# A change to a kernel

A Trainium2 kernel in Tile for eight cores. Each change is traced through the code before it is run; then its result is given, and at the end why.

## The inputs

From the reference program:

~~~python
D_MODEL = 1024
BATCH = 1
SEQ = 1024
DEPTH = 1
CHUNK = 64
N_META = 16
D_MIX = D_MODEL
D_LRU = D_MIX // 2
D_ATT = D_MIX - D_LRU
N_ATT_HEADS = 4
ATT_VDIM = D_ATT // N_ATT_HEADS
ATT_QKDIM = ATT_VDIM // 2
D_QK = N_ATT_HEADS * 2 * ATT_QKDIM
ROT_DIM = ATT_QKDIM // 4
ROPE_THETA = 500000.0
N_LRU_BLOCKS = 8
LRU_BLOCK = D_LRU // N_LRU_BLOCKS
CONV_W = 4
LRU_C = 8.0
Q_BLOCK = 128
EPS = 1e-6
SUBLN_EPS = 1e-5
D_IN = 2 * D_QK + D_ATT + D_ATT + D_LRU + D_LRU
kernel_name = "hybrid_diffattn_rglru_meta_chunk_causal"
_first_inputs = setup_float32
_narrow_inputs = setup_float32
~~~

## The kernel

This version passes the check below.

~~~python
import numpy as np
import concourse.bass as bass
import concourse.tile as tile
from concourse import mybir
from concourse.libnrt import PhysicalAddress, get_dma_mask_from_physical, logical_to_physical_core_id
AF = mybir.ActivationFunctionType
OP = mybir.AluOpType
AX = mybir.AxisListType
BF = mybir.dt.bfloat16
F32 = mybir.dt.float32
EIGHT = ("core_a", "core_b", "hbm")
LAM_INIT = 0.2
EPS = 1e-6
SUBLN_EPS = 1e-5
T = 1040
H = 528
BIG = -1.0e30
def input_shard_spec():
    return {
        "x": (None, EIGHT, None),
        "conv_w": (None, None, EIGHT),
        "conv_b": (None, EIGHT),
        "w_rgate": (None, EIGHT, None, None),
        "b_rgate": (None, EIGHT),
        "w_igate": (None, EIGHT, None, None),
        "b_igate": (None, EIGHT),
        "lru_L": (None, EIGHT),
    }
def _bf16(a):
    import ml_dtypes
    return np.ascontiguousarray(np.asarray(a, np.float32).astype(ml_dtypes.bfloat16))
def _consts():
    c = np.zeros((128, 256), np.float32)
    c[:, 0:128] = np.eye(128)
    for b in (0, 64):
        for i in range(8):
            c[b + i + 8, 128 + b + i] = -1.0
            c[b + i, 128 + b + i + 8] = 1.0
    return c
def _mask_rows():
    m = np.zeros((32, T + 1024), np.float32)
    m[0, 0:T] = 1.0
    for j in range(8):
        m[1 + j, 16 + 128 * j + 64:16 + 128 * j + 128] = BIG
        m[1 + j, T + 128 * j:T + 128 * j + 64] = 1.0
    return m
def _rope_rows():
    pos = np.arange(T, dtype=np.float32)
    inv = np.power(np.float32(500000.0), -np.arange(0, 16, 2, dtype=np.float32) / np.float32(16))
    ang = pos[:, None] * inv[None, :].astype(np.float32)
    cos, sin = np.cos(ang).T, np.sin(ang).T
    return np.stack([np.concatenate([cos, cos]), np.concatenate([sin, sin])], axis=1)
def kernel(tc, ins, outs):
    nc = tc.nc
    groups = [list(range(8))]
    pid = nc.partition_id()
    head = pid // 2
    par = pid % 2
    cst = nc.inline_tensor(_bf16(_consts()), name="cst_tab")
    mask_d = nc.inline_tensor(_bf16(_mask_rows()), name="mask_tab")
    rope_d = nc.inline_tensor(_bf16(_rope_rows()), name="rope_tab")
    fac_d = nc.inline_tensor(np.array([[1.0, 0.0], [0.0, 1.0]], np.float32), name="fac_tab")
    x, out = ins["x"], outs[0]
    w_in, w_out = ins["w_in"], ins["w_out"]
    PE, ACT, DVE, POOL = mybir.EngineType.PE, mybir.EngineType.Activation, mybir.EngineType.DVE, mybir.EngineType.Pool
    with tc.sbuf_pool(name="sb", bufs=1) as sb, \
         tc.psum_pool(name="ps", bufs=1) as ps, \
         nc.allow_non_contiguous_dma(reason="small vectors"):
        order = tc.manual_schedule(engines={PE, ACT, DVE, POOL})
        order.__enter__()
        def S(shape, dt, name, bufs=None):
            if bufs is None:
                return sb.tile(shape, dt, name=name)
            return sb.tile(shape, dt, name=name, tag=name, bufs=bufs)
        def big(shape=(128, 1024), dt=F32):
            return ps.tile(list(shape), dt, name="big", tag="big", bufs=2)
        def gen(shape, dt=F32):
            return ps.tile(list(shape), dt, name="gen", tag="gen", bufs=4)
        x_nat = S([128, 1024], BF, "x_nat")
        nc.sync.dma_start(out=x_nat[:, 0:256], in_=x[0, :, 0:256])
        nw8 = S([8, 128], BF, "nw8")
        nc.sync.dma_start(out=nw8[:], in_=ins["norm_w"][0, :].rearrange("(k p) -> k p", p=128))
        nc.sync.dma_start(out=x_nat[:, 256:1024], in_=x[0, :, 256:1024])
        cc = S([128, 256], BF, "cc")
        ident, perm = cc[:, 0:128], cc[:, 128:256]
        ones = S([128, 128], BF, "ones")
        nc.gpsimd.memset(ones[:], 1.0)
        nc.gpsimd.affine_select(out=ident, in_=ones[:], pattern=[[1, 128]], compare_op=OP.is_equal, fill=0.0, base=0, channel_multiplier=-1)
        nc.scalar.preload_act_table_set("natural_log_exp_and_others")
        w3 = w_in[0, :, :].rearrange("(k p) c -> p k c", p=128)
        wl = S([128, 8, 128], BF, "wl")
        wqk = S([128, 8, 128], BF, "wqk")
        for ks_ in (slice(0, 4), slice(4, 8)):
            for b, (w, c) in enumerate(((wl, 2048), (wl, 2560), (wqk, 0), (wqk, 512))):
                e = nc.scalar if w is wl and ks_.start == 0 else nc.sync
                e.dma_start(out=w[:, ks_, 64 * (b % 2):64 * (b % 2) + 64], in_=w3[:, ks_, bass.ds(pid * 64 + c, 64)])
        xm = S([16, 1024], BF, "xm")
        nc.gpsimd.dma_start(out=xm[:], in_=ins["meta_tokens"][:, :])
        nwb = S([16, 1024], BF, "nwb")
        nc.gpsimd.dma_start(out=nwb[:], in_=ins["norm_w"][0:1, :].to_broadcast([16, 1024]))
        va = S([128, 8, 130], BF, "va")
        vo = S([128, 4, 2, 130], BF, "vo")
        nc.gpsimd.memset(vo[:, :, :, 128:130], 1.0)
        vm = S([128, 130], BF, "vm")
        nc.gpsimd.memset(vm[:], 0.0)
        nc.gpsimd.memset(vm[0:16, 128:129], 1.0)
        kmT = S([128, 128], BF, "kmT")
        nc.gpsimd.memset(kmT[:], 0.0)
        lxb = S([128, 3 + T], BF, "lxb")
        nc.gpsimd.memset(lxb[:, 0:3], 0.0)
        sr = S([12, 2, 64], BF, "sr")
        wri = S([128, 128], BF, "wri")
        rt = S([128, 2, T], BF, "rt")
        kqT = S([128, T + 1024], BF, "kqT")
        kT, qT = kqT[:, 0:T], kqT[:, T:T + 1024]
        fab = S([128, 2], F32, "fab")
        sw = S([128, 128], BF, "sw")
        wz = S([128, 512], BF, "wz")
        nc.vector.memset(wz[:], 1.0)
        wu = big()
        def warm(n):
            for j in range(n):
                nc.tensor.matmul(wu[:, 0:512], wz[:, 0:128], wz[:], start=True, stop=True)
        warm(4)
        nc.vector.memset(rt[:, 0, :], 1.0)
        nc.vector.memset(rt[:, 1, :], 0.0)
        eps_t = S([128, 3], F32, "eps_t")
        nc.vector.memset(eps_t[:, 0:1], EPS)
        nc.vector.memset(eps_t[:, 1:2], SUBLN_EPS)
        nc.vector.memset(eps_t[:, 2:3], 1e-36)
        nmz = S([128, 8, 128], BF, "nmz")
        junk = S([128, 1024], BF, "junk")
        junk2 = S([128, 512], BF, "junk2")
        pieces = ((0, 1), (1, 2), (3, 3), (6, 2))
        where = {k0 + j: (n, j) for n, (k0, kn) in enumerate(pieces) for j in range(kn)}
        uT = [S([128, kn, 128], BF, f"uT{i}") for i, (k0, kn) in enumerate(pieces)]
        ev = [S([128, 8, kn, 128], BF, f"ev{i}") for i, (k0, kn) in enumerate(pieces)]
        pn = gen([128, 8], BF)
        nc.tensor.transpose(pn[:], nw8[:], cc[0:8, 0:8])
        nwT = S([128, 8], F32, "nwT")
        nc.vector.tensor_copy(out=nwT[:], in_=pn[:])
        for i, (k0, kn) in enumerate(pieces):
            tp = gen([128, 3, 128], BF)
            for j in range(kn):
                k = k0 + j
                nc.tensor.transpose(tp[:, j, :], x_nat[:, 128 * k:128 * k + 128], ident)
            if i == 0:
                warm(1)
            for j in range(kn):
                k = k0 + j
                if k % 2 == 0:
                    nc.vector.tensor_scalar(out=uT[i][:, j, :], in0=tp[:, j, :], scalar1=nwT[:, k:k + 1], scalar2=None, op0=OP.mult)
                else:
                    nc.scalar.activation(out=uT[i][:, j, :], in_=tp[:, j, :], func=AF.Copy, scale=nwT[:, k:k + 1])
        st = S([128, 4], F32, "st")
        nc.scalar.activation(out=junk[:, 0:512], in_=x_nat[:, 0:512], func=AF.Square, accum_out=st[:, 0:1])
        nc.vector.tensor_tensor_reduce(out=junk2[:], in0=x_nat[:, 512:1024], in1=x_nat[:, 512:1024], scale=1.0, scalar=1024.0 * EPS,
                                       op0=OP.mult, op1=OP.add, accum_out=st[:, 1:2])
        nc.vector.tensor_tensor(out=st[:, 2:3], in0=st[:, 0:1], in1=st[:, 1:2], op=OP.add)
        nc.scalar.activation(out=st[:, 3:4], in_=st[:, 2:3], func=AF.Ln, scale=1.0 / 1024)
        nc.scalar.activation(out=st[:, 3:4], in_=st[:, 3:4], func=AF.Exp, scale=-0.5)
        rs = st[:, 3:4]
        rh = S([128, 2], BF, "rh")
        nc.vector.tensor_copy(out=rh[:, 0:1], in_=rs)
        nc.vector.tensor_tensor(out=rh[:, 1:2], in0=rs, in1=rh[:, 0:1], op=OP.subtract)
        rs5 = S([128, 1], F32, "rs5")
        nc.vector.tensor_scalar(out=rs5[:], in0=rs, scalar1=0.5, scalar2=None, op0=OP.mult)
        warm(3)
        rr = S([2, 128], BF, "rr")
        ra_rs = S([2, 8, 128], BF, "ra_rs")
        on64 = S([64, 128], F32, "on64")
        nc.vector.memset(on64[:], 1.0)
        on2 = S([2, 128], BF, "on2")
        nc.vector.memset(on2[:], 1.0)
        NP = len(pieces)
        pl = big()
        pk = big()
        def proj(k):
            n, j = where[k]
            for w, p in ((wl, pl), (wqk, pk)) if k < 7 else ((wqk, pk), (wl, pl)):
                for hf in range(2):
                    nc.tensor.matmul(p[:, 512 * hf:512 * hf + 512], w[:, k, :], ev[n][:, 4 * hf:4 * hf + 4, j, :], start=(k == 0), stop=(k == 7))
        def st_rr():
            ptr = gen([2, 128], BF)
            nc.tensor.transpose(ptr[:], rh[:], ident)
            nc.vector.tensor_copy(out=rr[:], in_=ptr[:])
        with tc.collective(replica_groups=groups, shared_outs=[e[:] for e in ev] + [ra_rs[:]], sems=NP + 1) as cl:
            for i in range(NP):
                inc = cl.remote_dma_broadcast_einops(ev[i][:], uT[i][:], remote_sem=cl.sems[i], repeat="R p k t -> S p R k t")
            nc.gpsimd.dma_start(out=sr[0:4, :, :], in_=ins["conv_w"][0, :, :].unsqueeze(1).to_broadcast([4, 2, 64]))
            for i, n in enumerate(("conv_b", "b_rgate", "b_igate", "lru_L", "lambda_q1", "lambda_q2", "lambda_k1", "lambda_k2")):
                nc.gpsimd.dma_start(out=sr[4 + i:5 + i, :, :], in_=ins[n][0:1, :].unsqueeze(1).to_broadcast([1, 2, 64]))
            for i in range(NP):
                cl.wait_inc(cl.sems[i], inc, acquire=[ev[i][:]])
                if i == 0:
                    proj(0)
                    st_rr()
                    incr = cl.remote_dma_broadcast_einops(ra_rs[:], rr[:], remote_sem=cl.sems[NP], repeat="R p t -> S p R t")
            cl.wait_inc(cl.sems[NP], incr, acquire=[ra_rs[:]])
        nc.sync.dma_start(out=perm, in_=cst[:, 128:256])
        nc.sync.dma_start(out=rt[0:16, :, :], in_=rope_d[:, :, :])
        nc.sync.dma_start(out=rt[64:80, :, :], in_=rope_d[:, :, :])
        nc.sync.dma_start(out=kqT[64:96, :], in_=mask_d[:, :])
        for i, n in enumerate(("w_rgate", "w_igate")):
            nc.sync.dma_start(out=wri[:, 64 * i:64 * i + 64], in_=ins[n][0, :, :, :].to_broadcast([2, 64, 64]))
        nc.vector.memset(kqT[96:128, :], 0.0)
        nc.gpsimd.memset(nmz[:], 0.0)
        wg = S([128, 8, 512], BF, "wg")
        wo = S([128, 8, 1024], BF, "wo")
        fw = S([128, 1024], BF, "fw")
        def st_meta():
            tpm = gen([128, 8, 16], BF)
            for k in range(8):
                nc.tensor.transpose(tpm[:, k, :], um[:, 128 * k:128 * k + 128], cc[0:16, 0:16])
            umT = S([128, 8, 16], BF, "umT")
            nc.vector.tensor_copy(out=umT[:], in_=tpm[:])
            return umT
        sm0 = S([16, 2], F32, "sm0")
        nc.scalar.activation(out=junk[0:16, :], in_=xm[:], func=AF.Square, accum_out=sm0[:, 0:1])
        nc.scalar.activation(out=sm0[:, 1:2], in_=sm0[:, 0:1], func=AF.Ln, scale=1.0 / 1024, bias=eps_t[0:16, 0:1])
        nc.scalar.activation(out=sm0[:, 1:2], in_=sm0[:, 1:2], func=AF.Exp, scale=-0.5)
        um = S([16, 1024], BF, "um")
        nc.vector.scalar_tensor_tensor(out=um[:], in0=xm[:], scalar=sm0[:, 1:2], in1=nwb[:], op0=OP.mult, op1=OP.mult)
        wv = S([128, 8, 512], BF, "wv")
        for k in (0, 4):
            nc.sync.dma_start(out=wv[:, k:k + 4, :], in_=w3[:, k:k + 4, 1024:1536])
        nc.sync.dma_start(out=fab[:], in_=fac_d[bass.ds(par, 1), :].to_broadcast([128, 2]))
        nc.sync.dma_start(out=sw[:], in_=ins["subln_w"][0:1, :].to_broadcast([128, 128]))
        for k in range(1, 4):
            proj(k)
        umT = st_meta()
        proj(4)
        proj(5)
        def proj_m(w):
            pt = gen([128, 16])
            for k in range(8):
                nc.tensor.matmul(pt[:], w[:, k, :], umT[:, k, :], start=(k == 0), stop=(k == 7))
            return pt
        pm = proj_m(wl)
        nc.vector.tensor_copy(out=lxb[0:64, 3:19], in_=pm[0:64, :])
        kq0 = S([128, T], BF, "kq0")
        pm = proj_m(wqk)
        nc.vector.tensor_copy(out=kq0[:, 0:16], in_=pm[:])
        rx = [gen([128, 512]) for hf in range(2)]
        for hf in range(2):
            nc.tensor.matmul(rx[hf][:], on2[:], ra_rs[:, 4 * hf:4 * hf + 4, :], start=True, stop=True)
        rxs = S([128, 1024], F32, "rxs")
        for hf in range(2):
            nc.scalar.activation(out=rxs[:, 512 * hf:512 * hf + 512], in_=rx[hf][:], func=AF.Copy)
        proj(6)
        psr = gen([128, 12])
        nc.tensor.matmul(psr[:], sr[:].rearrange("p a c -> p (a c)"), cc[0:12, 0:12], start=True, stop=True)
        svf = S([128, 12], F32, "svf")
        nc.vector.tensor_copy(out=svf[:], in_=psr[:])
        dg = S([64, 4, 64], BF, "dg")
        def st_dg(j):
            nc.gpsimd.tensor_scalar(out=dg[:, j, :], in0=cc[0:64, 0:64], scalar1=svf[0:64, j:j + 1], scalar2=None, op0=OP.mult)
        hb = S([128, 2], F32, "hb")
        nc.vector.tensor_scalar(out=hb[:], in0=svf[:, 5:7], scalar1=0.5, scalar2=None, op0=OP.mult)
        L = svf[:, 7:8]
        spt = S([128, 8], F32, "spt")
        nc.vector.scalar_tensor_tensor(out=spt[:, 0:1], in0=L, scalar=-1.0, in1=L, op0=OP.mult, op1=OP.min)
        nc.vector.tensor_scalar(out=spt[:, 5:6], in0=L, scalar1=-1.0, scalar2=0.0, op0=OP.mult, op1=OP.max)
        st_dg(0)
        st_dg(1)
        nc.scalar.activation(out=spt[:, 1:2], in_=spt[:, 0:1], func=AF.Exp)
        nc.gpsimd.tensor_scalar(out=spt[:, 2:3], in0=spt[:, 1:2], scalar1=1.0, scalar2=None, op0=OP.add)
        st_dg(2)
        st_dg(3)
        nc.scalar.activation(out=spt[:, 3:4], in_=spt[:, 2:3], func=AF.Ln)
        lpr = S([64, 2], F32, "lpr")
        nc.vector.tensor_tensor(out=lpr[:], in0=svf[0:64, 8:10], in1=svf[0:64, 10:12], op=OP.mult)
        proj(7)
        pls = gen([128, 2])
        nc.tensor.matmul(pls[:], on64[:], lpr[:], start=True, stop=True)
        ls = S([128, 4], F32, "ls")
        nc.scalar.activation(out=ls[:, 0:2], in_=pls[:], func=AF.Exp)
        def evac(dst, o, src, hf):
            nc.vector.tensor_tensor(out=dst[:, o + 512 * hf:o + 512 * hf + 512], in0=src[:, 512 * hf:512 * hf + 512], in1=rxs[:, 512 * hf:512 * hf + 512], op=OP.mult)
        evac(kq0, 16, pk, 0)
        lraw = S([128, 1024], F32, "lraw")
        for hf in range(2):
            hs = slice(512 * hf, 512 * hf + 512)
            nc.scalar.activation(out=lraw[:, hs], in_=pl[:, hs], func=AF.Copy)
            nc.gpsimd.tensor_tensor(out=lxb[:, 19 + 512 * hf:531 + 512 * hf], in0=lraw[:, hs], in1=rxs[:, hs], op=OP.mult)
        nc.scalar.preload_act_table_set("exp_and_others")
        pv = gen([128, 4, 128])
        def st_v(ks_):
            for k in ks_:
                n, j = where[k]
                nc.tensor.matmul(pv[:].rearrange("p a b -> p (a b)"), uT[n][:, j, :], wv[:, k, :], start=(k == 0), stop=(k == 7))
            if k == 7:
                for c in range(2):
                    nc.scalar.activation(out=vo[:, :, c, 0:128], in_=pv[:], func=AF.Copy, scale=rs)
        st_v((0,))
        prm = gen([128, 16])
        nc.tensor.matmul(prm[:], perm, kq0[:, 0:16], start=True, stop=True)
        prp = gen([128, 512])
        nc.tensor.matmul(prp[:], perm, kq0[:, 16:528], start=True, stop=True)
        st_v(range(1, 8))
        pvm = gen([16, 128])
        for k in range(8):
            nc.tensor.matmul(pvm[:], umT[:, k, :], wv[:, k, bass.ds(head * 128, 128)], start=(k == 0), stop=(k == 7))
        kc = S([128, T], BF, "kc")
        ks = S([128, T], BF, "ks")
        def rope_meta():
            nc.vector.tensor_tensor(out=ks[:, 0:16], in0=prm[:], in1=rt[:, 1, 0:16], op=OP.mult)
        def rope(hf):
            lo, hi, xlo = 528 * hf, 528 + 512 * hf, 16 + 512 * hf
            if hf == 0:
                rope_meta()
                pr = prp
            else:
                pr = gen([128, 512])
                nc.tensor.matmul(pr[:], perm, kq0[:, xlo:hi], start=True, stop=True)
            nc.vector.tensor_tensor(out=kc[:, lo:hi], in0=kq0[:, lo:hi], in1=rt[:, 0, lo:hi], op=OP.mult)
            nc.vector.tensor_tensor(out=ks[:, xlo:hi], in0=pr[:], in1=rt[:, 1, xlo:hi], op=OP.mult)
            nc.vector.tensor_tensor(out=kT[0:64, lo:hi], in0=kc[64:128, lo:hi], in1=ks[64:128, lo:hi], op=OP.add)
            nc.vector.tensor_tensor(out=qT[0:64, 512 * hf:512 * hf + 512], in0=kc[0:64, xlo:hi], in1=ks[0:64, xlo:hi], op=OP.add)
        rope(0)
        evac(kq0, 16, pk, 1)
        nc.vector.tensor_copy(out=vm[0:16, 0:128], in_=pvm[:])
        nc.gpsimd.tensor_copy(out=kmT[:, 0:16], in_=kT[:, 0:16])
        with tc.collective(replica_groups=groups, shared_outs=[va[:]], sems=1) as cl:
            inc = cl.remote_dma_broadcast_einops(va[:], vo[:].rearrange("p a b c -> p (a b) c"), remote_sem=cl.sems[0], rearrange="R p S c -> S p R c")
            nc.gpsimd.tensor_copy(out=wg[0:1, 0, 0:1], in_=vo[0:1, 0, 0, 0:1])
            nc.sync.dma_start(out=wg[:], in_=w3[:, :, 1536:2048])
            nc.gpsimd.tensor_copy(out=wo[:, 0, 0:1], in_=vo[:, 0, 0, 0:1])
            nc.gpsimd.tensor_copy(out=wo[:, 4, 0:1], in_=vo[:, 0, 0, 0:1])
            nc.gpsimd.tensor_copy(out=fw[0:1, 0:1], in_=vo[0:1, 0, 0, 0:1])
            wol = w_out[0, 512:1024, :].rearrange("(r s c) f -> r c s f", r=8, s=4)
            for r in range(8):
                nc.sync.dma_start(out=wo[16 * r:16 * r + 16, 4:8, :], in_=wol[r])
            nc.sync.dma_start(out=wo[:, 0:4, :], in_=w_out[0, 0:512, :].rearrange("(h p) f -> p h f", p=128))
            nc.sync.dma_start(out=fw[:], in_=ins["final_norm_w"][:].rearrange("(o f) -> o f", o=1).to_broadcast([128, 1024]))
            nc.gpsimd.tensor_scalar(out=spt[:, 4:5], in0=spt[:, 2:3], scalar1=-1.0, scalar2=None, op0=OP.add)
            nc.gpsimd.tensor_tensor(out=spt[:, 4:5], in0=spt[:, 1:2], in1=spt[:, 4:5], op=OP.subtract)
            nc.gpsimd.tensor_tensor(out=spt[:, 3:4], in0=spt[:, 3:4], in1=spt[:, 4:5], op=OP.add)
            nc.gpsimd.tensor_tensor(out=spt[:, 3:4], in0=spt[:, 3:4], in1=spt[:, 5:6], op=OP.add)
            sp4 = S([128, 2], F32, "sp4")
            nc.gpsimd.tensor_scalar(out=sp4[:, 0:1], in0=spt[:, 3:4], scalar1=4.0, scalar2=None, op0=OP.mult)
            nc.gpsimd.tensor_scalar(out=sp4[:, 1:2], in0=spt[:, 3:4], scalar1=-4.0, scalar2=None, op0=OP.mult)
            nc.gpsimd.tensor_scalar(out=ls[:, 2:3], in0=ls[:, 1:2], scalar1=ls[:, 0:1], scalar2=-LAM_INIT, op0=OP.subtract, op1=OP.add)
            fac = S([128, 1], F32, "fac")
            nc.gpsimd.tensor_scalar(out=fac[:], in0=ls[:, 2:3], scalar1=fab[:, 1:2], scalar2=fab[:, 0:1], op0=OP.mult, op1=OP.add)
            swf = S([128, 128], F32, "swf")
            nc.gpsimd.tensor_scalar(out=swf[:], in0=sw[:], scalar1=0.5 * (1.0 - LAM_INIT), scalar2=rs, op0=OP.mult, op1=OP.mult)
            cl.wait_inc(cl.sems[0], inc, acquire=[va[:]])
        order.__exit__(None, None, None)
        order = tc.manual_schedule(engines={ACT, POOL})
        order.__enter__()
        ra = S([128, 8, 128], BF, "ra")
        rl = S([128, 4, 128], BF, "rl")
        exchange = tc.collective(replica_groups=groups, shared_outs=[ra[:], rl[:]], sems=2)
        cl = exchange.__enter__()
        sgl = S([128, 1024], F32, "sgl")
        W = H // 2
        xc = S([128, 2, W], BF, "xc")
        def st_sgl():
            nc.scalar.activation(out=sgl[64:128, :], in_=lxb[64:128, 19:19 + 1024], func=AF.Tanh, scale=0.5)
        def st_conv(c):
            pc = gen([128, W])
            for b in range(2):
                o = 512 * b + W * c
                for j in range(4):
                    nc.tensor.matmul(pc[64 * b:64 * b + 64, :], dg[:, j, :], lxb[0:64, o + j:o + j + W], start=(j == 0), stop=(j == 3))
            nc.scalar.activation(out=xc[:, c, :], in_=pc[:], func=AF.Identity, bias=svf[:, 4:5])
        sg2 = S([128, 512], F32, "sg2")
        def st_sg2(b):
            if b == 0:
                nc.gpsimd.tensor_scalar(out=sgl[64:128, :], in0=sgl[64:128, :], scalar1=1.0, scalar2=None, op0=OP.add)
            nc.gpsimd.tensor_tensor(out=sg2[64 * b:64 * b + 64, :], in0=sgl[64:128, 512 * b:512 * b + 512], in1=lxb[64:128, 19 + 512 * b:531 + 512 * b], op=OP.mult)
        tg = S([128, 512], F32, "tg")
        G = S([128, 4, 128], F32, "G")
        gate_psum = []
        def st_gate_mm():
            pgt = gen([128, 512])
            gate_psum.append(pgt)
            for k in range(8):
                n, j = where[k]
                nc.tensor.matmul(pgt[:], uT[n][:, j, :], wg[:, k, :], start=(k == 0), stop=(k == 7))
        def st_gate_act():
            pgt = gate_psum[0]
            nc.scalar.activation(out=tg[:], in_=pgt[:], func=AF.Tanh, scale=rs5[:])
        def st_gate_dve():
            pgt = gate_psum[0]
            nc.vector.scalar_tensor_tensor(out=G[:].rearrange("p a b -> p (a b)"), in0=tg[:], scalar=1.0, in1=pgt[:], op0=OP.add, op1=OP.mult)
            nc.gpsimd.tensor_tensor(out=G[:], in0=G[:], in1=swf[:].unsqueeze(1).to_broadcast([128, 4, 128]), op=OP.mult)
        SC = 0.125
        mxm = S([128, 8], F32, "mxm")
        oo = S([128, 8, 128], BF, "oo")
        probs = {}
        def meta_max(hf):
            smm = gen([128, 4, 16])
            for i in range(4):
                q0 = 512 * hf + 128 * i
                nc.tensor.matmul(smm[:, i, :], qT[:, q0:q0 + 128], kT[:, 0:16], start=True, stop=True)
            nc.vector.tensor_reduce(out=mxm[:, 4 * hf:4 * hf + 4], in_=smm[:], axis=AX.X, op=OP.max, negate=True)
        def st_scores(i):
            qs = slice(128 * i, 128 * i + 128)
            nk = 128 * (i + 1)
            mx = S([128, 2], F32, "mx", 3)
            for n, a in enumerate(range(0, nk, 512)):
                b = min(a + 512, nk)
                p = gen([128, 512])
                nc.tensor.matmul(p[:, 0:b - a], qT[:, qs], kT[:, 16 + a:16 + b], start=True, stop=True)
                nc.vector.tensor_reduce(out=mx[:, n:n + 1], in_=p[:, 0:b - a], axis=AX.X, op=OP.max, negate=True)
            if nk <= 512:
                nc.vector.tensor_tensor(out=nmz[:, i, 64:65], in0=mx[:, 0:1], in1=mxm[:, i:i + 1], op=OP.min)
            else:
                nc.vector.scalar_tensor_tensor(out=nmz[:, i, 64:65], in0=mx[:, 0:1], scalar=mx[:, 1:2], in1=mxm[:, i:i + 1], op0=OP.min, op1=OP.min)
        def st_row(i):
            pr = gen([128, 128])
            nc.tensor.matmul(pr[:], nmz[:, i, :], ident, start=True, stop=True)
            nc.scalar.activation(out=qT[64:65, 128 * i:128 * i + 128], in_=pr[64:65, :], func=AF.Copy)
        def st_probs(i):
            qs = slice(128 * i, 128 * i + 128)
            P = S([128, 9, 128], BF, "P", 3)
            p = gen([128, 4, 128]) if i < 3 else big((128, 8, 128))
            for j in range(i + 1):
                nc.tensor.matmul(p[:, j, :], kT[:, 16 + 128 * j:144 + 128 * j], qT[:, qs], start=True, stop=True)
            if i < 7:
                nc.tensor.matmul(p[:, i + 1, :], kmT[:], qT[:, qs], start=True, stop=True)
                nc.scalar.activation(out=P[:, 0:i + 2, :], in_=p[:, 0:i + 2, :], func=AF.Exp, scale=SC)
            else:
                pe = gen([128, 128])
                nc.tensor.matmul(pe[:], kmT[:], qT[:, qs], start=True, stop=True)
                nc.scalar.activation(out=P[:, 0:8, :], in_=p[:], func=AF.Exp, scale=SC)
                nc.scalar.activation(out=P[:, 8, :], in_=pe[:], func=AF.Exp, scale=SC)
            probs[i] = P
        def st_av(i):
            P = probs[i]
            o = gen([128, 132])
            for j in range(i + 1):
                nc.tensor.matmul(o[:, 0:129], P[:, j, :], va[:, j, 0:129], start=(j == 0), stop=False)
            nc.tensor.matmul(o[:, 0:129], P[:, i + 1, :], vm[:, 0:129], start=False, stop=True)
            rc = S([128, 1], F32, "rc", 2)
            nc.vector.reciprocal(out=rc[:], in_=o[:, 128:129])
            nc.vector.tensor_scalar(out=oo[:, i, :], in0=o[:, 0:128], scalar1=rc[:], scalar2=fac[:], op0=OP.mult, op1=OP.mult)
        th = S([128, H], F32, "th")
        aa = S([128, H], F32, "aa")
        tr = []
        def st_gates(g):
            if True:
                t_ = S([128, H], F32, f"tri{g}")
                for c in range(2):
                    pg = gen([128, W])
                    for b in (0, 64):
                        nc.tensor.matmul(pg[b:b + 64, :], wri[b:b + 64, 64 * g:64 * g + 64], xc[b:b + 64, c, :], start=True, stop=True)
                    nc.scalar.activation(out=t_[:, W * c:W * c + W], in_=pg[:], func=AF.Tanh, scale=0.5, bias=hb[:, g:g + 1])
                tr.append(t_)
        ix = S([128, H], F32, "ix")
        a2 = S([128, H], F32, "a2")
        m2 = S([128, H], F32, "m2")
        mu = S([128, H], F32, "mu")
        bb = S([128, H], F32, "bb")
        def st_th():
            nc.scalar.activation(out=th[:], in_=tr[0][:], func=AF.Tanh, scale=sp4[:, 0:1], bias=sp4[:, 0:1])
            nc.scalar.activation(out=aa[:], in_=tr[0][:], func=AF.Exp, scale=sp4[:, 1:2], bias=sp4[:, 1:2])
            nc.gpsimd.tensor_scalar(out=ix[:], in0=tr[1][:], scalar1=1.0, scalar2=0.25, op0=OP.add, op1=OP.mult)
            nc.gpsimd.tensor_tensor(out=ix[:], in0=ix[:], in1=xc[:].rearrange("p c w -> p (c w)"), op=OP.mult)
            nc.gpsimd.tensor_tensor(out=a2[:], in0=aa[:], in1=aa[:], op=OP.mult)
            nc.vector.scalar_tensor_tensor(out=m2[:], in0=a2[:], scalar=1.0, in1=th[:], op0=OP.add, op1=OP.mult)
            nc.vector.memset(m2[0:64, 0:1], 1.0)
        def st_mu():
            nc.scalar.preload_act_table_set("natural_log_exp_and_others")
            nc.scalar.activation(out=mu[:], in_=m2[:], func=AF.Ln, bias=eps_t[:, 2:3])
            nc.scalar.activation(out=mu[:], in_=mu[:], func=AF.Exp, scale=0.5)
            nc.gpsimd.tensor_tensor(out=bb[:], in0=mu[:], in1=ix[:], op=OP.mult)
        hh = S([128, H], F32, "hh")
        h0 = S([128, 1], F32, "h0")
        yg = S([64, 1024], BF, "yg")
        def st_scan(b):
            if b == 0:
                nc.vector.tensor_tensor_scan(out=hh[0:64, :], data0=aa[0:64, :], data1=bb[0:64, :], initial=0.0, op0=OP.mult, op1=OP.add)
                nc.vector.tensor_copy(out=h0[64:128, :], in_=hh[0:64, H - 1:H])
            else:
                nc.vector.tensor_tensor_scan(out=hh[64:128, 16:H], data0=aa[64:128, 16:H], data1=bb[64:128, 16:H], initial=h0[64:128, :], op0=OP.mult, op1=OP.add)
            bs = slice(64 * b, 64 * b + 64)
            nc.gpsimd.tensor_tensor(out=yg[:, 512 * b:512 * b + 512], in0=hh[bs, 16:H], in1=sg2[bs, :], op=OP.mult)
        meta_max(0)
        st_scores(0)
        st_scores(1)
        st_row(0)
        st_conv(0)
        st_conv(1)
        st_scores(2)
        st_row(1)
        st_probs(0)
        rope(1)
        st_gates(0)
        st_gates(1)
        st_scores(3)
        st_row(2)
        st_probs(1)
        st_th()
        st_row(3)
        st_probs(2)
        meta_max(1)
        st_scores(4)
        st_sgl()
        st_gate_mm()
        st_gate_act()
        st_sg2(0)
        st_sg2(1)
        st_scores(5)
        st_row(4)
        st_probs(3)
        st_av(0)
        st_mu()
        st_scores(6)
        st_row(5)
        st_probs(4)
        st_av(1)
        st_scores(7)
        st_row(6)
        st_probs(5)
        st_av(2)
        st_gate_dve()
        st_av(3)
        st_row(7)
        st_probs(6)
        st_scan(0)
        st_av(4)
        st_probs(7)
        st_scan(1)
        st_av(5)
        st_av(6)
        st_av(7)
        inc1 = cl.remote_dma_broadcast_einops(rl[:], yg[:], remote_sem=cl.sems[1], rearrange="R (s c) (S t) -> S (R c) s t", sizes={"s": 4, "t": 128})
        inc0 = cl.remote_dma_broadcast_einops(ra[:], oo[:], remote_sem=cl.sems[0], rearrange="R p S c -> S p R c")
        cl.wait_inc(cl.sems[1], inc1, acquire=[rl[:]])
        cl.wait_inc(cl.sems[0], inc0, acquire=[ra[:]])
        exchange.__exit__(None, None, None)
        order.__exit__(None, None, None)
        parts = ((0, 512), (512, 768), (768, 1024))
        po = [gen([128, c1 - c0]) for c0, c1 in parts]
        for n, (c0, c1) in enumerate(parts):
            nc.tensor.matmul(po[n][:], ident, x_nat[:, c0:c1], start=True, stop=False)
            for i in range(4):
                nc.tensor.matmul(po[n][:], rl[:, i, :], wo[:, 4 + i, c0:c1], start=False, stop=False)
        dd = S([128, 4, 128], F32, "dd")
        fs = S([128, 12], F32, "fs")
        for h2 in range(2):
            nc.vector.tensor_tensor(out=dd[:, 2 * h2:2 * h2 + 2, :], in0=ra[:, 4 * h2:4 * h2 + 4:2, :], in1=ra[:, 4 * h2 + 1:4 * h2 + 4:2, :], op=OP.add)
        for h in range(4):
            if h < 2:
                nc.scalar.activation(out=junk[:, 0:128], in_=dd[:, h, :], func=AF.Square, accum_out=fs[:, h:h + 1])
            else:
                nc.vector.tensor_tensor_reduce(out=junk2[:, 0:128], in0=dd[:, h, :], in1=dd[:, h, :], scale=1.0, scalar=0.0,
                                               op0=OP.mult, op1=OP.add, accum_out=fs[:, h:h + 1])
        nc.vector.tensor_tensor(out=dd[:], in0=dd[:], in1=G[:], op=OP.mult)
        nc.scalar.activation(out=fs[:, 4:8], in_=fs[:, 0:4], func=AF.Ln, scale=1.0 / 128, bias=eps_t[:, 1:2])
        nc.scalar.activation(out=fs[:, 4:8], in_=fs[:, 4:8], func=AF.Exp, scale=-0.5)
        on = S([128, 4, 128], BF, "on")
        aT = S([128, 4, 128], BF, "aT")
        pa = big((128, 4, 128), BF)
        for h2 in range(2):
            for h in (2 * h2, 2 * h2 + 1):
                if h % 2 == 0:
                    nc.vector.tensor_scalar(out=on[:, h, :], in0=dd[:, h, :], scalar1=fs[:, 4 + h:5 + h], scalar2=None, op0=OP.mult)
                else:
                    nc.scalar.activation(out=on[:, h, :], in_=dd[:, h, :], func=AF.Copy, scale=fs[:, 4 + h:5 + h])
                nc.tensor.transpose(pa[:, h, :], on[:, h, :], ident)
            if h2 == 0:
                nc.vector.tensor_copy(out=aT[:, 0:2, :], in_=pa[:, 0:2, :])
            else:
                nc.scalar.activation(out=aT[:, 2:4, :], in_=pa[:, 2:4, :], func=AF.Copy)
        ex = S([128, 1024], F32, "ex")
        for n, (c0, c1) in enumerate(parts):
            for h in range(4):
                nc.tensor.matmul(po[n][:], aT[:, h, :], wo[:, h, c0:c1], start=False, stop=(h == 3))
            nc.scalar.activation(out=junk[:, c0:c1], in_=po[n][:], func=AF.Square, accum_out=fs[:, 8 + n:9 + n])
            if n == 2:
                nc.vector.tensor_reduce(out=fs[:, 11:12], in_=fs[:, 8:11], axis=AX.X, op=OP.add)
            nc.vector.tensor_tensor(out=ex[:, c0:c1], in0=po[n][:], in1=fw[:, c0:c1], op=OP.mult)
        nc.scalar.activation(out=fs[:, 11:12], in_=fs[:, 11:12], func=AF.Ln, scale=1.0 / 1024, bias=eps_t[:, 0:1])
        nc.scalar.activation(out=fs[:, 11:12], in_=fs[:, 11:12], func=AF.Exp, scale=-0.5)
        NF = 4
        FW = 1024 // NF
        fin = [S([128, FW], BF, f"fin{i}") for i in range(NF)]
        allo = [S([128, 8, FW], BF, f"allo{i}") for i in range(NF)]
        for i in range(NF):
            cs = slice(FW * i, FW * i + FW)
            nc.vector.tensor_scalar(out=fin[i][:], in0=ex[:, cs], scalar1=fs[:, 11:12], scalar2=None, op0=OP.mult)
        ov = out[0, :, :].rearrange("(r p) f -> p r f", p=128)
        with tc.collective(replica_groups=groups, shared_outs=[a[:] for a in allo], sems=NF) as cl:
            for arm in tc.SwitchCoreId([mybir.EngineType.Pool, mybir.EngineType.SP], n=256):
                rank = arm.logical % 8
                phys = [logical_to_physical_core_id(arm.logical - rank + r, arm.node_id_4) for r in range(8)]
                to = PhysicalAddress.from_phys(phys[0], node_id=arm.node_id_4)
                masks = [get_dma_mask_from_physical(p, phys[0]) for p in phys]
                arrivals = sum(m.bit_count() for m in masks)
                for i in range(NF):
                    cl.remote_dma(allo[i][:, rank, :], fin[i][:], remote_sem=cl.sems[i], pid=to.pnc, routing_id=to.rid, dma_engine_mask=masks[rank])
                if rank == 0:
                    for i in range(NF):
                        cl.wait_inc(cl.sems[i], arrivals, acquire=[allo[i][:]])
                        nc.sync.dma_start(out=ov[:, :, FW * i:FW * i + FW], in_=allo[i][:])
~~~

## The check

Each version is built for the chip and then run in the instruction-level simulator with its race detector on. The run must end, and the outputs must be finite and agree with the reference within bounds. A version can fail by a data race, a semaphore race, a deadlock, NaN or inf, wrong values, a read of memory that it has not written, or a refusal by the build. The simulator fills memory that was never written with NaN and refuses most reads of bytes that still belong to an earlier tile. Tile gives a tile its slot at its first write; tiles of one tag take their slots in the order in which the code first writes them, while other ready work may be reordered; a deadlock over slots is found when the kernel is built. The race detector takes semaphore waits and drains, with what follows from them, as order. Queue order serves between TensorE's matmuls and transposes, except in the row-tile case below; on another engine it does not order a compute instruction's write after an earlier compute instruction's read, whatever the distance. It also counts as data races, when nothing orders them, two engines on one PSUM bank and 32-partition quadrant, reads included; two matmuls from different row tiles of one tiling mode into one bank and quadrant; and two Pool instructions in which different Q7 cores both read or both write the same 16 partitions, the cores being counted from each operand's start partition. A wait on an engine's compute instruction covers its earlier compute instructions. Most reads of SBUF or PSUM bytes last written under another tensor's name are refused, padding included.

## Change 1, to the kernel above

~~~diff
--- before.py
+++ after.py
@@ -108,7 +108,8 @@
         nc.gpsimd.memset(kmT[:], 0.0)
         lxb = S([128, 3 + T], BF, "lxb")
         nc.gpsimd.memset(lxb[:, 0:3], 0.0)
-        sr = S([12, 2, 64], BF, "sr")
+        sr = S([8, 2, 64], BF, "sr")
+        lr4 = S([4, 64], BF, "lr4")
         wri = S([128, 128], BF, "wri")
         rt = S([128, 2, T], BF, "rt")
         kqT = S([128, T + 1024], BF, "kqT")
@@ -188,7 +189,7 @@
             for i in range(NP):
                 inc = cl.remote_dma_broadcast_einops(ev[i][:], uT[i][:], remote_sem=cl.sems[i], repeat="R p k t -> S p R k t")
             nc.gpsimd.dma_start(out=sr[0:4, :, :], in_=ins["conv_w"][0, :, :].unsqueeze(1).to_broadcast([4, 2, 64]))
-            for i, n in enumerate(("conv_b", "b_rgate", "b_igate", "lru_L", "lambda_q1", "lambda_q2", "lambda_k1", "lambda_k2")):
+            for i, n in enumerate(("conv_b", "b_rgate", "b_igate", "lru_L")):
                 nc.gpsimd.dma_start(out=sr[4 + i:5 + i, :, :], in_=ins[n][0:1, :].unsqueeze(1).to_broadcast([1, 2, 64]))
             for i in range(NP):
                 cl.wait_inc(cl.sems[i], inc, acquire=[ev[i][:]])
@@ -224,6 +225,8 @@
         wv = S([128, 8, 512], BF, "wv")
         for k in (0, 4):
             nc.sync.dma_start(out=wv[:, k:k + 4, :], in_=w3[:, k:k + 4, 1024:1536])
+        for i, n in enumerate(("lambda_q1", "lambda_q2", "lambda_k1", "lambda_k2")):
+            nc.sync.dma_start(out=lr4[i:i + 1, :], in_=ins[n][0:1, :])
         nc.sync.dma_start(out=fab[:], in_=fac_d[bass.ds(par, 1), :].to_broadcast([128, 2]))
         nc.sync.dma_start(out=sw[:], in_=ins["subln_w"][0:1, :].to_broadcast([128, 128]))
         for k in range(1, 4):
@@ -248,9 +251,9 @@
         for hf in range(2):
             nc.scalar.activation(out=rxs[:, 512 * hf:512 * hf + 512], in_=rx[hf][:], func=AF.Copy)
         proj(6)
-        psr = gen([128, 12])
-        nc.tensor.matmul(psr[:], sr[:].rearrange("p a c -> p (a c)"), cc[0:12, 0:12], start=True, stop=True)
-        svf = S([128, 12], F32, "svf")
+        psr = gen([128, 8])
+        nc.tensor.matmul(psr[:], sr[:].rearrange("p a c -> p (a c)"), cc[0:8, 0:8], start=True, stop=True)
+        svf = S([128, 8], F32, "svf")
         nc.vector.tensor_copy(out=svf[:], in_=psr[:])
         dg = S([64, 4, 64], BF, "dg")
         def st_dg(j):
@@ -268,13 +271,7 @@
         st_dg(2)
         st_dg(3)
         nc.scalar.activation(out=spt[:, 3:4], in_=spt[:, 2:3], func=AF.Ln)
-        lpr = S([64, 2], F32, "lpr")
-        nc.vector.tensor_tensor(out=lpr[:], in0=svf[0:64, 8:10], in1=svf[0:64, 10:12], op=OP.mult)
         proj(7)
-        pls = gen([128, 2])
-        nc.tensor.matmul(pls[:], on64[:], lpr[:], start=True, stop=True)
-        ls = S([128, 4], F32, "ls")
-        nc.scalar.activation(out=ls[:, 0:2], in_=pls[:], func=AF.Exp)
         def evac(dst, o, src, hf):
             nc.vector.tensor_tensor(out=dst[:, o + 512 * hf:o + 512 * hf + 512], in0=src[:, 512 * hf:512 * hf + 512], in1=rxs[:, 512 * hf:512 * hf + 512], op=OP.mult)
         evac(kq0, 16, pk, 0)
@@ -289,9 +286,8 @@
             for k in ks_:
                 n, j = where[k]
                 nc.tensor.matmul(pv[:].rearrange("p a b -> p (a b)"), uT[n][:, j, :], wv[:, k, :], start=(k == 0), stop=(k == 7))
-            if k == 7:
-                for c in range(2):
-                    nc.scalar.activation(out=vo[:, :, c, 0:128], in_=pv[:], func=AF.Copy, scale=rs)
+        def st_vo(c):
+            nc.scalar.activation(out=vo[:, :, c, 0:128], in_=pv[:], func=AF.Copy, scale=rs)
         st_v((0,))
         prm = gen([128, 16])
         nc.tensor.matmul(prm[:], perm, kq0[:, 0:16], start=True, stop=True)
@@ -317,43 +313,11 @@
             nc.vector.tensor_tensor(out=ks[:, xlo:hi], in0=pr[:], in1=rt[:, 1, xlo:hi], op=OP.mult)
             nc.vector.tensor_tensor(out=kT[0:64, lo:hi], in0=kc[64:128, lo:hi], in1=ks[64:128, lo:hi], op=OP.add)
             nc.vector.tensor_tensor(out=qT[0:64, 512 * hf:512 * hf + 512], in0=kc[0:64, xlo:hi], in1=ks[0:64, xlo:hi], op=OP.add)
+        def st_kq():
+            evac(kq0, 16, pk, 1)
         rope(0)
-        evac(kq0, 16, pk, 1)
-        nc.vector.tensor_copy(out=vm[0:16, 0:128], in_=pvm[:])
         nc.gpsimd.tensor_copy(out=kmT[:, 0:16], in_=kT[:, 0:16])
-        with tc.collective(replica_groups=groups, shared_outs=[va[:]], sems=1) as cl:
-            inc = cl.remote_dma_broadcast_einops(va[:], vo[:].rearrange("p a b c -> p (a b) c"), remote_sem=cl.sems[0], rearrange="R p S c -> S p R c")
-            nc.gpsimd.tensor_copy(out=wg[0:1, 0, 0:1], in_=vo[0:1, 0, 0, 0:1])
-            nc.sync.dma_start(out=wg[:], in_=w3[:, :, 1536:2048])
-            nc.gpsimd.tensor_copy(out=wo[:, 0, 0:1], in_=vo[:, 0, 0, 0:1])
-            nc.gpsimd.tensor_copy(out=wo[:, 4, 0:1], in_=vo[:, 0, 0, 0:1])
-            nc.gpsimd.tensor_copy(out=fw[0:1, 0:1], in_=vo[0:1, 0, 0, 0:1])
-            wol = w_out[0, 512:1024, :].rearrange("(r s c) f -> r c s f", r=8, s=4)
-            for r in range(8):
-                nc.sync.dma_start(out=wo[16 * r:16 * r + 16, 4:8, :], in_=wol[r])
-            nc.sync.dma_start(out=wo[:, 0:4, :], in_=w_out[0, 0:512, :].rearrange("(h p) f -> p h f", p=128))
-            nc.sync.dma_start(out=fw[:], in_=ins["final_norm_w"][:].rearrange("(o f) -> o f", o=1).to_broadcast([128, 1024]))
-            nc.gpsimd.tensor_scalar(out=spt[:, 4:5], in0=spt[:, 2:3], scalar1=-1.0, scalar2=None, op0=OP.add)
-            nc.gpsimd.tensor_tensor(out=spt[:, 4:5], in0=spt[:, 1:2], in1=spt[:, 4:5], op=OP.subtract)
-            nc.gpsimd.tensor_tensor(out=spt[:, 3:4], in0=spt[:, 3:4], in1=spt[:, 4:5], op=OP.add)
-            nc.gpsimd.tensor_tensor(out=spt[:, 3:4], in0=spt[:, 3:4], in1=spt[:, 5:6], op=OP.add)
-            sp4 = S([128, 2], F32, "sp4")
-            nc.gpsimd.tensor_scalar(out=sp4[:, 0:1], in0=spt[:, 3:4], scalar1=4.0, scalar2=None, op0=OP.mult)
-            nc.gpsimd.tensor_scalar(out=sp4[:, 1:2], in0=spt[:, 3:4], scalar1=-4.0, scalar2=None, op0=OP.mult)
-            nc.gpsimd.tensor_scalar(out=ls[:, 2:3], in0=ls[:, 1:2], scalar1=ls[:, 0:1], scalar2=-LAM_INIT, op0=OP.subtract, op1=OP.add)
-            fac = S([128, 1], F32, "fac")
-            nc.gpsimd.tensor_scalar(out=fac[:], in0=ls[:, 2:3], scalar1=fab[:, 1:2], scalar2=fab[:, 0:1], op0=OP.mult, op1=OP.add)
-            swf = S([128, 128], F32, "swf")
-            nc.gpsimd.tensor_scalar(out=swf[:], in0=sw[:], scalar1=0.5 * (1.0 - LAM_INIT), scalar2=rs, op0=OP.mult, op1=OP.mult)
-            cl.wait_inc(cl.sems[0], inc, acquire=[va[:]])
-        order.__exit__(None, None, None)
-        order = tc.manual_schedule(engines={ACT, POOL})
-        order.__enter__()
-        ra = S([128, 8, 128], BF, "ra")
-        rl = S([128, 4, 128], BF, "rl")
-        exchange = tc.collective(replica_groups=groups, shared_outs=[ra[:], rl[:]], sems=2)
-        cl = exchange.__enter__()
-        sgl = S([128, 1024], F32, "sgl")
+        sgl = S([128, 1024], BF, "sgl")
         W = H // 2
         xc = S([128, 2, W], BF, "xc")
         def st_sgl():
@@ -367,16 +331,30 @@
             nc.scalar.activation(out=xc[:, c, :], in_=pc[:], func=AF.Identity, bias=svf[:, 4:5])
         sg2 = S([128, 512], F32, "sg2")
         def st_sg2(b):
-            if b == 0:
-                nc.gpsimd.tensor_scalar(out=sgl[64:128, :], in0=sgl[64:128, :], scalar1=1.0, scalar2=None, op0=OP.add)
-            nc.gpsimd.tensor_tensor(out=sg2[64 * b:64 * b + 64, :], in0=sgl[64:128, 512 * b:512 * b + 512], in1=lxb[64:128, 19 + 512 * b:531 + 512 * b], op=OP.mult)
+            nc.vector.scalar_tensor_tensor(out=sg2[64 * b:64 * b + 64, :], in0=sgl[64:128, 512 * b:512 * b + 512], scalar=1.0,
+                                           in1=lxb[64:128, 19 + 512 * b:531 + 512 * b], op0=OP.add, op1=OP.mult)
+        fac = S([128, 1], F32, "fac")
+        def st_lam():
+            plr = gen([64, 4])
+            nc.tensor.matmul(plr[:], lr4[:], cc[0:4, 0:4], start=True, stop=True)
+            lrs = S([64, 4], F32, "lrs")
+            nc.vector.tensor_copy(out=lrs[:], in_=plr[:])
+            lpr = S([64, 2], F32, "lpr")
+            nc.vector.tensor_tensor(out=lpr[:], in0=lrs[:, 0:2], in1=lrs[:, 2:4], op=OP.mult)
+            pls = gen([128, 2])
+            nc.tensor.matmul(pls[:], on64[:], lpr[:], start=True, stop=True)
+            ls = S([128, 4], F32, "ls")
+            nc.scalar.activation(out=ls[:, 0:2], in_=pls[:], func=AF.Exp)
+            nc.gpsimd.tensor_scalar(out=ls[:, 2:3], in0=ls[:, 1:2], scalar1=ls[:, 0:1], scalar2=-LAM_INIT, op0=OP.subtract, op1=OP.add)
+            nc.gpsimd.tensor_scalar(out=fac[:], in0=ls[:, 2:3], scalar1=fab[:, 1:2], scalar2=fab[:, 0:1], op0=OP.mult, op1=OP.add)
         tg = S([128, 512], F32, "tg")
         G = S([128, 4, 128], F32, "G")
         gate_psum = []
-        def st_gate_mm():
-            pgt = gen([128, 512])
-            gate_psum.append(pgt)
-            for k in range(8):
+        def st_gate_mm(part):
+            if part == 0:
+                gate_psum.append(gen([128, 512]))
+            pgt = gate_psum[0]
+            for k in range(4 * part, 4 * part + 4):
                 n, j = where[k]
                 nc.tensor.matmul(pgt[:], uT[n][:, j, :], wg[:, k, :], start=(k == 0), stop=(k == 7))
         def st_gate_act():
@@ -389,7 +367,7 @@
         SC = 0.125
         mxm = S([128, 8], F32, "mxm")
         oo = S([128, 8, 128], BF, "oo")
-        probs = {}
+        probs, avs = {}, {}
         def meta_max(hf):
             smm = gen([128, 4, 16])
             for i in range(4):
@@ -399,7 +377,7 @@
         def st_scores(i):
             qs = slice(128 * i, 128 * i + 128)
             nk = 128 * (i + 1)
-            mx = S([128, 2], F32, "mx", 3)
+            mx = S([128, 2], F32, "mx", 5)
             for n, a in enumerate(range(0, nk, 512)):
                 b = min(a + 512, nk)
                 p = gen([128, 512])
@@ -415,7 +393,7 @@
             nc.scalar.activation(out=qT[64:65, 128 * i:128 * i + 128], in_=pr[64:65, :], func=AF.Copy)
         def st_probs(i):
             qs = slice(128 * i, 128 * i + 128)
-            P = S([128, 9, 128], BF, "P", 3)
+            P = S([128, 9, 128], BF, "P", 8)
             p = gen([128, 4, 128]) if i < 3 else big((128, 8, 128))
             for j in range(i + 1):
                 nc.tensor.matmul(p[:, j, :], kT[:, 16 + 128 * j:144 + 128 * j], qT[:, qs], start=True, stop=True)
@@ -434,7 +412,10 @@
             for j in range(i + 1):
                 nc.tensor.matmul(o[:, 0:129], P[:, j, :], va[:, j, 0:129], start=(j == 0), stop=False)
             nc.tensor.matmul(o[:, 0:129], P[:, i + 1, :], vm[:, 0:129], start=False, stop=True)
-            rc = S([128, 1], F32, "rc", 2)
+            avs[i] = o
+        def st_norm(i):
+            o = avs[i]
+            rc = S([128, 1], F32, "rc", 4)
             nc.vector.reciprocal(out=rc[:], in_=o[:, 128:129])
             nc.vector.tensor_scalar(out=oo[:, i, :], in0=o[:, 0:128], scalar1=rc[:], scalar2=fac[:], op0=OP.mult, op1=OP.mult)
         th = S([128, H], F32, "th")
@@ -460,6 +441,7 @@
             nc.gpsimd.tensor_scalar(out=ix[:], in0=tr[1][:], scalar1=1.0, scalar2=0.25, op0=OP.add, op1=OP.mult)
             nc.gpsimd.tensor_tensor(out=ix[:], in0=ix[:], in1=xc[:].rearrange("p c w -> p (c w)"), op=OP.mult)
             nc.gpsimd.tensor_tensor(out=a2[:], in0=aa[:], in1=aa[:], op=OP.mult)
+        def st_m2():
             nc.vector.scalar_tensor_tensor(out=m2[:], in0=a2[:], scalar=1.0, in1=th[:], op0=OP.add, op1=OP.mult)
             nc.vector.memset(m2[0:64, 0:1], 1.0)
         def st_mu():
@@ -481,52 +463,93 @@
         meta_max(0)
         st_scores(0)
         st_scores(1)
+        st_vo(0)
         st_row(0)
+        st_vo(1)
+        with tc.collective(replica_groups=groups, shared_outs=[va[:]], sems=1) as cl:
+            inc = cl.remote_dma_broadcast_einops(va[:], vo[:].rearrange("p a b c -> p (a b) c"), remote_sem=cl.sems[0], rearrange="R p S c -> S p R c")
+            nc.gpsimd.tensor_copy(out=wg[0:1, 0, 0:1], in_=vo[0:1, 0, 0, 0:1])
+            nc.sync.dma_start(out=wg[:], in_=w3[:, :, 1536:2048])
+            nc.gpsimd.tensor_copy(out=wo[:, 0, 0:1], in_=vo[:, 0, 0, 0:1])
+            nc.gpsimd.tensor_copy(out=wo[:, 4, 0:1], in_=vo[:, 0, 0, 0:1])
+            nc.gpsimd.tensor_copy(out=fw[0:1, 0:1], in_=vo[0:1, 0, 0, 0:1])
+            wol = w_out[0, 512:1024, :].rearrange("(r s c) f -> r c s f", r=8, s=4)
+            for r in range(8):
+                nc.sync.dma_start(out=wo[16 * r:16 * r + 16, 4:8, :], in_=wol[r])
+            nc.sync.dma_start(out=wo[:, 0:4, :], in_=w_out[0, 0:512, :].rearrange("(h p) f -> p h f", p=128))
+            nc.sync.dma_start(out=fw[:], in_=ins["final_norm_w"][:].rearrange("(o f) -> o f", o=1).to_broadcast([128, 1024]))
+            nc.gpsimd.tensor_scalar(out=spt[:, 4:5], in0=spt[:, 2:3], scalar1=-1.0, scalar2=None, op0=OP.add)
+            nc.gpsimd.tensor_tensor(out=spt[:, 4:5], in0=spt[:, 1:2], in1=spt[:, 4:5], op=OP.subtract)
+            nc.gpsimd.tensor_tensor(out=spt[:, 3:4], in0=spt[:, 3:4], in1=spt[:, 4:5], op=OP.add)
+            nc.gpsimd.tensor_tensor(out=spt[:, 3:4], in0=spt[:, 3:4], in1=spt[:, 5:6], op=OP.add)
+            sp4 = S([128, 2], F32, "sp4")
+            nc.gpsimd.tensor_scalar(out=sp4[:, 0:1], in0=spt[:, 3:4], scalar1=4.0, scalar2=None, op0=OP.mult)
+            nc.gpsimd.tensor_scalar(out=sp4[:, 1:2], in0=spt[:, 3:4], scalar1=-4.0, scalar2=None, op0=OP.mult)
+            swf = S([128, 128], F32, "swf")
+            nc.gpsimd.tensor_scalar(out=swf[:], in0=sw[:], scalar1=0.5 * (1.0 - LAM_INIT), scalar2=rs, op0=OP.mult, op1=OP.mult)
+            cl.wait_inc(cl.sems[0], inc, acquire=[va[:]])
+        ra = S([128, 8, 128], BF, "ra")
+        rl = S([128, 4, 128], BF, "rl")
+        exchange = tc.collective(replica_groups=groups, shared_outs=[ra[:], rl[:]], sems=2)
+        cl = exchange.__enter__()
+        st_kq()
+        st_scores(2)
         st_conv(0)
-        st_conv(1)
-        st_scores(2)
         st_row(1)
         st_probs(0)
+        st_conv(1)
         rope(1)
+        nc.vector.tensor_copy(out=vm[0:16, 0:128], in_=pvm[:])
         st_gates(0)
-        st_gates(1)
-        st_scores(3)
         st_row(2)
         st_probs(1)
+        st_scores(3)
+        st_gates(1)
         st_th()
+        meta_max(1)
+        st_probs(2)
         st_row(3)
-        st_probs(2)
-        meta_max(1)
         st_scores(4)
+        st_probs(3)
         st_sgl()
-        st_gate_mm()
+        st_lam()
+        st_m2()
+        st_gate_mm(0)
+        st_row(4)
+        st_scores(5)
+        st_probs(4)
+        st_gate_mm(1)
         st_gate_act()
+        st_gate_dve()
+        st_row(5)
+        st_scores(6)
+        st_mu()
+        st_av(0)
+        st_norm(0)
+        st_probs(5)
+        st_av(1)
+        st_norm(1)
+        st_row(6)
+        st_scores(7)
+        st_av(2)
+        st_norm(2)
+        st_row(7)
+        st_av(3)
+        st_norm(3)
         st_sg2(0)
         st_sg2(1)
-        st_scores(5)
-        st_row(4)
-        st_probs(3)
-        st_av(0)
-        st_mu()
-        st_scores(6)
-        st_row(5)
-        st_probs(4)
-        st_av(1)
-        st_scores(7)
-        st_row(6)
-        st_probs(5)
-        st_av(2)
-        st_gate_dve()
-        st_av(3)
-        st_row(7)
         st_probs(6)
         st_scan(0)
         st_av(4)
+        st_norm(4)
         st_probs(7)
         st_scan(1)
         st_av(5)
+        st_norm(5)
         st_av(6)
+        st_norm(6)
         st_av(7)
+        st_norm(7)
         inc1 = cl.remote_dma_broadcast_einops(rl[:], yg[:], remote_sem=cl.sems[1], rearrange="R (s c) (S t) -> S (R c) s t", sizes={"s": 4, "t": 128})
         inc0 = cl.remote_dma_broadcast_einops(ra[:], oo[:], remote_sem=cl.sems[0], rearrange="R p S c -> S p R c")
         cl.wait_inc(cl.sems[1], inc1, acquire=[rl[:]])
~~~

### Trace

1. Hunks in order.
- `sr` shrinks to 8 rows; `lr4` [4,64] is new.
- The four lambda DMAs move from the gpsimd queue into `sr` to the sync queue into `lr4`.
- `psr` and `svf` go to 8 columns, with identity `cc[0:8, 0:8]`.
- `lpr`, `pls` and `ls` leave the prologue for `st_lam`.
- The `vo` copies become `st_vo(c)`.
- `evac(kq0, 16, pk, 1)` becomes `st_kq`; the `vm` copy and the `va` collective move later.
- The switch of schedule to `{ACT, POOL}` disappears, so PE and DVE keep code order through attention.
- `sgl` becomes BF, and `st_sg2` is one DVE instruction per half.
- `st_gate_mm` splits in two, `st_av` splits off `st_norm`, `st_th` splits off `st_m2`.
- Buffers: `mx` 3 to 5, `P` 3 to 8, `rc` 2 to 4. The stage list is reordered.

2. `sr` and `svf`. Rows 0..3 hold `conv_w`, rows 4..7 hold conv_b, b_rgate, b_igate and lru_L. The matmul has K=8 and M=128 and writes [128,8]. Remaining reads are `svf[0:64, j:j + 1]` for j 0..3, `svf[:, 4:5]`, `svf[:, 5:7]` and `svf[:, 7:8]`. No read of columns 8..11 survives.

3. `lr4`. Four sync DMAs write rows 0..3, 64 elements each, with ATT_QKDIM = 128 // 2 = 64. Could this need a cast, which the DMA page allows only from GpSimd? The dtype of the lambda inputs is not printed. Sync already loads `x`, `w_in`, `norm_w`, `subln_w` and `w_rgate` into BF tiles, so those are BF; the lambdas are probably the same, but this remains a small open point. `plr` = `lr4`.T @ I4 gives [64,4], and the 64x4 tile is fully written before `lrs` copies it. `lrs[:, 0:2]` times `lrs[:, 2:4]` gives q1·k1 and q2·k2, the old pairing. `pls` uses `on64` and F32 `lpr` as before. ACT writes `ls[:, 0:2]`; Pool writes `ls[:, 2:3]` and then `fac`. `fab` is loaded earlier.

4. Names at call time. `st_lam` is called after `fab`, `on64` and `lr4` are written. `st_norm` reads `fac`, first at `st_norm(0)`, well after `st_lam()`. `swf` and `sp4` are assigned in the moved collective, which precedes `st_th` and `st_gate_dve`. `ra`, `rl` and `cl` are assigned before the sends.

5. Do the `gen` slots deadlock now that PE and DVE are in code order? There are four slots. Before attention: `pv`, `prm`, `prp` and `pvm` fill all four. `rope(0)` reads `prm` and `prp`, so two slots come free with no further PE work. `smm` and the two score tiles rotate through those, each freed by its DVE reduction. A strict rotation would give `smm` the slot of `pv`, whose last read `st_vo(1)` follows the `st_row(0)` copy on ACT, and that would be a cycle. Slots, however, are taken from a free pool at first write, so `smm` takes a free one. `st_row(0)` takes one; `st_vo(1)` frees `pv`.

6. Continuing with `pvm` alone held: `scores(2)`, `conv(0)`, `row(1)`, `probs(0)`, `conv(1)` and the `pr` of `rope(1)` use three slots, each read by an instruction that stands before the next need. The `vm` copy then frees `pvm`. Middle trip: `pgt` is held from `st_gate_mm(0)` to `st_gate_dve()`; between them `row(4)` needs one, `scores(5)` (768 keys) two, and `probs(4)` uses `big`. The peak is three. Last trip: `probs(7)` takes `pe` and a `big` tile, and each `o` of `st_av` is freed by the `st_norm` on the next line. Executing the code in order is always possible.

7. `big` has two slots. `pl` is freed by the `lraw` copies, `pk` by `st_kq()`. The first `big` in attention is `probs(3)`, after `st_kq`. No cycle. Banks: 4 + 2·2 = 8.

8. Does any early stage read late data? `rope(0)` touches columns 0..527 of `kq0`, which the meta copy and `evac` half 0 wrote. `scores(0)` to `scores(2)` read at most `kT[:, 16:400]` and the first `qT` half. `rope(1)` needs `kq0[:, 528:1040]`, written by `st_kq` (16+512=528). `scores(3)` reads to 528; `meta_max(1)` and `scores(4)` follow `rope(1)`.

9. Order per index: scores(i) before row(i), row(i) before probs(i), probs(i) before av(i). Index 0: scores, row, probs, av 0. Index 3: scores(3), row(3), probs(3), av(3). Index 7: scores(7), row(7), probs(7), av(7). Indices 2, 5 and 6 hold as well. `vm` is filled before `st_av(0)`, and `va` is acquired by the moved wait. Thus the subtracted maximum is always present, and no score sees its row 64 already replaced.

10. The moved `va` collective. Its source `vo` has columns 128:130 from the Pool memset and 0:128 for c=0 and c=1 from `st_vo`. Both calls stand before the send. Pool holds at the wait; what must happen first on any core is `st_row(0)`, both `st_vo` and the scores, which need no Pool work later than `kmT`. So no core's `va` send depends on the arrival of another core's `va` data. The semaphore and increment are used as a pair still.

11. `st_sg2`: `sgl[64:128]` and `lxb[64:128]` both start at partition 64, so the cross-quadrant hazard on the Trainium skill's VectorE page is not met. Output F32 SBUF is legal. `lxb[64:128, 19:1043]` is fully written; `sgl` is written only in 64:128 and read only there. (tanh+1)·l equals the former value apart from BF rounding of tanh, at most about 2^-9 absolute times l. Removing two kinds of Pool instruction leaves no new Q7 overlap: Pool still reads `sg2[bs, :]` in disjoint halves.

12. `pgt` accumulation in two parts: k 0..3 with start at 0, k 4..7 with stop at 7. Could matmuls between them clear its bits? The PSUM page says `first_mm` clears only the bank it writes, and `pgt` owns its bank until released.

13. Activation tables: every Tanh (`st_gates`, `st_th`, `st_sgl`, `st_gate_act`) precedes `st_mu`; later Exp is in the loaded set too. `st_m2` precedes `st_mu`, `st_mu` precedes the scans, and `st_sg2` precedes `st_scan(0)`.

14. Space: `P` adds 5·2304 = 11520 bytes, `sgl` returns 2048. Adding the tiles gives roughly 190 KB of the about 213 KB usable, so more than 15 KiB is left.

15. Weighing. The riskiest new access is `smm` taking a slot while `pv` and `pvm` are held; the reads of `prm` and `prp` in `rope(0)` close it. Residual doubts are the lambda dtype over the sync queue and slot handling under the longer manual order. The forecast is a pass.

Verdict before the run: it passes the check (chance of passing: 86 in 100).

### Result

The version passed the check.

## Why change 1 passed

A near version deadlocked:

~~~text
concourse.bass_interp.DeadlockException: Deadlock detected!
Tile P_566 (needed by I-573, InstActivation from kernel.py::402) is waiting for a slot of tag 'P' (without tag= or offset=, a tile's tag is its name) of pool 'sb' (bufs=3); all of that tag's slots are held by P_483, P_517, P_548.
If the tiles on a line above must be live at the same time, raise bufs= for their tag or give some of them another tag.
Core 0, ins I-574, InstActivation from kernel.py::324 deadlocked waiting for instruction I-573, InstActivation from kernel.py::402 to start in instruction I-574
[cut]
~~~

From that version to this one:

~~~diff
--- before.py
+++ after.py
@@ -378,5 +378,5 @@
             qs = slice(128 * i, 128 * i + 128)
             nk = 128 * (i + 1)
-            mx = S([128, 2], F32, "mx", 3)
+            mx = S([128, 2], F32, "mx", 5)
             for n, a in enumerate(range(0, nk, 512)):
                 b = min(a + 512, nk)
@@ -394,5 +394,5 @@
         def st_probs(i):
             qs = slice(128 * i, 128 * i + 128)
-            P = S([128, 9, 128], BF, "P", 3)
+            P = S([128, 9, 128], BF, "P", 8)
             p = gen([128, 4, 128]) if i < 3 else big((128, 8, 128))
             for j in range(i + 1):
@@ -416,5 +416,5 @@
         def st_norm(i):
             o = avs[i]
-            rc = S([128, 1], F32, "rc", 2)
+            rc = S([128, 1], F32, "rc", 4)
             nc.vector.reciprocal(out=rc[:], in_=o[:, 128:129])
             nc.vector.tensor_scalar(out=oo[:, i, :], in0=o[:, 0:128], scalar1=rc[:], scalar2=fac[:], op0=OP.mult, op1=OP.mult)
~~~

The easiest place to break was tag `P`, not PSUM. The new order writes `st_probs(0)` to `st_probs(4)` before `st_av(0)`, the first reader that releases a `P` tile. Five are then live; after `st_av(0)`, `st_probs(5)` makes it five again, so five is the peak. `P = S([128, 9, 128], BF, "P", 8)` gives each of the eight its own slot.

With 3, the near run's message says `P_566`, needed by I-573, waits while `P_483`, `P_517` and `P_548` hold every slot. I-574, an InstActivation, waits behind I-573. Likely `P_566` is `st_probs(3)` and I-574 is the Tanh of `st_sgl()`, the next call.

The rest of the cycle comes from the code. ACT keeps code order, so the copy in `st_row(4)` stays behind I-573. PE keeps code order too, so `st_av(0)` stays behind the matmuls of `st_probs(4)`, which read the `qT[64:65, ...]` row that this copy writes.

In the earlier passing kernel 3 slots sufficed because `st_av(0)` directly followed `st_probs(3)` and needed no later ACT result. The message names neither `mx` nor `rc`; raising only `P` was not run.

On a chip. No chip run of this version is shown, and a pass in the simulator leaves that open.

The trace in hindsight. The forecast was right, but the trace never counted the live `P` tiles: steps 5 to 7 count only `gen` and `big`, and step 14 takes `P` for space only. Step 6's "Executing the code in order is always possible" therefore lacked its deciding count, although it holds with 8 slots. Step 10 is false in "Pool holds at the wait": `cl.wait_inc` with its default executes nothing and itself holds no engine; later accesses of `va` wait. Recounted and sound: `P` grows by 5·2304 = 11520 bytes, `sgl` returns 2048, and the tiles come to about 190 KB. Step 3 guessed at the unprinted lambda dtype; the pass settles that for the build and simulator.

To carry over. When a reorder puts several producers before the first consumer on engines kept in code order, count the live tiles of every rotating tag, SBUF as well as PSUM. Then see whether the releasing consumer stands behind work that needs the blocked engine.
